# A change to a kernel

A Trainium2 kernel in raw Bass. Each change is traced through the code before it is run; then its result is given, and at the end why.

## The inputs

From the reference program:

~~~python
D_MODEL = 1024
BATCH = 1
SEQ = 512
DEPTH = 2
N_MIXERS = 2
N_NSA_LAYERS = (DEPTH + 1) // 2
N_RG_LAYERS = DEPTH // 2
EPS = 1e-6
NSA_HEADS = 16
NSA_GROUPS = 4
NSA_HPG = NSA_HEADS // NSA_GROUPS
HEAD_DIM = 64
CMP_STRIDE = 16
CMP_BLOCK = 2 * CMP_STRIDE
CMP_HIDDEN = 256
SEL_BLOCK = 64
SEL_TOP_N = 8
WINDOW = 512
Q_BLOCK = 128
N_BRANCH = 3
Q_DIM = NSA_HEADS * HEAD_DIM
KV_DIM = NSA_GROUPS * HEAD_DIM
NSA_IN = Q_DIM + 6 * KV_DIM + N_BRANCH * NSA_HEADS
RNN_WIDTH = 1408
RNN_BLOCKS = 16
RNN_BLOCK_W = RNN_WIDTH // RNN_BLOCKS
CONV_WIDTH = 4
RG_C = 8.0
FFN_HIDDEN = ((8 * D_MODEL // 3 + 255) // 256) * 256
N_ATTN_LAYERS = (DEPTH + 1) // 2
N_RWKV_LAYERS = DEPTH // 2
DA_HEADS = 8
DA_HEAD_DIM = D_MODEL // (2 * DA_HEADS)
DA_QBLOCK = 128
RMS_EPS = 1e-5
RW_HEAD = 64
RW_HEADS = D_MODEL // RW_HEAD
RW_DECAY_LORA = max(32, int(round(1.8 * D_MODEL ** 0.5 / 32)) * 32)
RW_AAA_LORA = max(32, int(round(1.8 * D_MODEL ** 0.5 / 32)) * 32)
RW_GN_EPS = 64e-5
def setup_inputs(seed=0):
    out = dict(first_inputs(seed))
    for name, value in second_inputs(seed + 1).items():
        if name != "x":
            out[name + "_2"] = value
    return out
def setup_inputs(seed=0):
    import zlib
    import numpy as np
    out = dict(_drawn_inputs(seed))
    spreads = {}
    factors = {'nsa_cmp_pos': 3.14,
     'nsa_q_gain': 5.862,
     'nsa_k_gain': 5.378,
     'rg_b_a': 8.0,
     'rg_b_x': 8.0,
     'attn_subln_g_2': 6.655,
     'rw_w1_2': 8.0,
     'rw_w2_2': 8.0,
     'rw_a0_2': 5.053,
     'rw_k_k_2': 7.627,
     'rw_k_a_2': 5.778,
     'rw_lnx_g_2': 21.73,
     'rw_lnx_b_2': 25.229,
     'moe_rg_b_2': 4.776,
     'moe_re_b_2': 6.945}
    for name, (base, spread) in spreads.items():
        noise = np.random.default_rng([zlib.crc32(name.encode()), seed]).standard_normal(out[name].shape)
        drawn = base * np.exp(spread * noise) if base else spread * noise
        out[name] = __import__('jax').numpy.asarray(drawn.astype(out[name].dtype))
    for name, factor in factors.items():
        out[name] = (out[name] * factor).astype(out[name].dtype)
    return out
~~~

## The kernel

This version passes the check below. Parts that the changes do not touch are left out, as marked.

~~~python
import math
from contextlib import ExitStack
import concourse.bass as bass
from concourse import mybir
F32 = mybir.dt.float32
F32R = mybir.dt.float32r
BF16 = mybir.dt.bfloat16
I32 = mybir.dt.int32
U32 = mybir.dt.uint32
P = 128
SEQ = 512
D = 1024
KD = D // P
# ... lines 14 to 16 left out
RNN = 1408
RB = 16
RW = RNN // RB
KR = RNN // P
# ... lines 21 to 28 left out
        self.eng, self.sem, self.n, self.base = eng, sem, 0, None
    def link(self, ins):
        self.n += 1
        ins.then_inc(self.sem, 1)
        self.eng.wait_ge(self.sem, self.n if self.base is None else self.base + self.n)
        return ins
# ... lines 35 to 62 left out
class EarlyWeights:
    def __init__(self, B, name, st, kt, cols, loads, tile=None, head=0, second=False, side="left"):
        self.B, self.head = B, head
# ... lines 66 to 73 left out
        if head:
            self.hi = st.enter_context(B.nc.sbuf_tensor(name + "_h0", [P, head, cols], F32R, side=side))
            self.lo = st.enter_context(B.nc.sbuf_tensor(name + "_l0", [P, head, cols], F32R, side=side))
# ... lines 77 to 83 left out
    def load(self, sp):
        for dst, src in self.loads:
            sp.dma_start(dst, src).then_inc(self.loaded, 16)
        if self.second is not None:
            for dst, src in self.second_loads:
                sp.dma_start(dst, src).then_inc(self.second_loaded, 16)
def dense(B, name, n, tiles, kt, kp, width, loads, x, act_body=None, dve_body=None, unrolled=False, xhi=None, xlo=None, is_split=False, pool_body=None, dve_head=None, norm=None, early=None, sp_tail=None, slots=None, coming=None):
    nc, ACT, ALU = B.nc, B.ACT, B.ALU
    with ExitStack() as st:
# ... lines 93 to 95 left out
        whi = st.enter_context(nc.sbuf_tensor(name + "_whi", [kp, 2, kt, tiles * width], F32R))
        wlo = st.enter_context(nc.sbuf_tensor(name + "_wlo", [kp, 2, kt, tiles * width], F32R))
# ... lines 98 to 101 left out
        ps = st.enter_context(nc.psum_tensor(name + "_ps", [P, 2 * tiles, SEQ], F32))
# ... lines 103 to 117 left out
        def _(sp):
            def load(i, slot, r):
                if early and is_first(i) or ahead and is_second(i):
                    return
                if not first(i):
                    sp.wait_ge(lo_done, i - 1)
                for dst, src in loads(slots[slot], i):
                    sp.dma_start(dst, src).then_inc(w_loaded[slot], 16)
# ... lines 126 to 135 left out
        def _(pe):
            def products(i, slot, r):
# ... lines 138 to 147 left out
                for o, k in order:
# ... lines 149 to 153 left out
                    high, low = whi[:, slot, k, cols], wlo[:, slot, k, cols]
                    if is_first(i) and k < head:
                        high, low = early.hi[:, k, cols], early.lo[:, k, cols]
# ... lines 157 to 210 left out
        def _(dve):
# ... lines 212 to 246 left out
            def split():
                if norm:
                    norm.ready_to_scale(dve)
                    for k in range(kt + 1):
                        if k < kt:
                            norm.scale(dve, k)
                        if k:
                            dve.wait_ge(x_hi_done, k)
                            norm.remainder(k - 1, xlo[:, k - 1], xhi[:, k - 1]).then_inc(x_split, 1)
# ... lines 256 to 262 left out
        last = B.nc.tensor.matmul(out[c * 32:(c + 1) * 32, 0:P], B.ones_d[:, 0:32], src[:, c * P:(c + 1) * P], start=(k == 0), stop=(k == KD - 1))
# ... lines 264 to 266 left out
        last = B.nc.tensor.matmul(out[:, c * P:(c + 1) * P], B.ident[:, 32 * c:32 * c + 1].broadcast_to([P, P]), rows, start=True, stop=True)
    return last
class RmsModulate:
    def __init__(self, B, name, st, gain, layer, part, scaled, rstd, summed_early=False):
        nc = B.nc
        self.summed_early = summed_early
        self.B, self.gain, self.layer, self.part, self.t, self.rstd = B, gain, layer, part, scaled, rstd
        self.coef = st.enter_context(nc.sbuf_tensor(name + "_coef", [P, KD], F32))
        self.ps = st.enter_context(nc.psum_tensor(name + "_ps", [P, SEQ], F32))
# ... lines 276 to 280 left out
    def square(self, act):
        B = self.B
        for k in self.on_act:
            B.nc.scalar.activation(self.t[:, k], B.xT[:, k], B.ACT.Square).then_inc(self.act_squared, 1)
    def square_rest(self, dve):
        B = self.B
# ... lines 287 to 289 left out
        B = self.B
# ... lines 291 to 301 left out
        B = self.B
# ... lines 303 to 305 left out
        B = self.B
# ... lines 307 to 309 left out
        B, ALU = self.B, self.B.ALU
        B.nc.vector.scalar_tensor_tensor(out=self.coef[:], in0=B.modT[:, self.layer, self.part + 1], scalar=1.0,
                                         in1=B.cols(self.gain, self.layer * KD, KD), op0=ALU.add, op1=ALU.mult).then_inc(self.coef_ready, 1)
# ... lines 313 to 319 left out
        B, ALU = self.B, self.B.ALU
        B.nc.vector.scalar_tensor_tensor(out=self.t[:, k], in0=B.xT[:, k], scalar=self.coef[:, k:k + 1], in1=self.ps[:],
                                         op0=ALU.mult, op1=ALU.mult).then_inc(self.scaled, 1)
    def remainder(self, k, xlo, xhi):
        B, ALU = self.B, self.B.ALU
        return B.nc.vector.scalar_tensor_tensor(out=xlo, in0=self.t[:, k], scalar=B.modT[:, self.layer, self.part, k:k + 1],
                                                in1=xhi.bitcast(F32), op0=ALU.add, op1=ALU.subtract)
def constants(B, norm, early):
    nc, A = B.nc, B.A
    ACT, ALU = B.ACT, B.ALU
    with ExitStack() as st:
        ps = st.enter_context(nc.psum_tensor("c_ps", [P, 7, 512], F32))
# ... lines 332 to 340 left out
        B.cmp_mask = st.enter_context(nc.sbuf_tensor("c_cmp_mask", [P, TC, 32], F32))
        B.router_loaded = nc.alloc_semaphore("router_loaded")
        B.ahead_loaded = [nc.alloc_semaphore(f"ahead_loaded{u}") for u in range(AHEAD)]
        B.y_dram = nc.dram_tensor("expert_rows", (ROOM * BLK, D), F32, kind="Internal").ap()
        pool_chain, turned, taken, masks_zero = B.sem("c_pool_chain"), B.sem("c_turned"), B.sem("c_taken"), B.sem("c_masks_zero")
        block = st.enter_context(nc.Block())
        B.vec = {}
# ... lines 348 to 368 left out
        def _(dve):
# ... lines 370 to 378 left out
            for u in range(4):
                dve.wait_ge(turned, u + 1)
                for q in range(2):
                    nc.vector.tensor_copy(B.xT[:, 2 * u + q], ps[:, (2 * u + q) % 4]).then_inc(taken, 1)
# ... lines 383 to 394 left out
        def _(act):
# ... lines 396 to 401 left out
            act.wait_ge(taken, KD)
# ... lines 403 to 434 left out
        def _(pe):
            pe.wait_ge(x_loaded, 16)
            pe.wait_ge(pool_chain, 2)
            for u in range(4):
                if u >= 2:
                    pe.wait_ge(taken, 2 * (u - 1))
# ... lines 441 to 464 left out
            pe.wait_ge(taken, KD)
# ... lines 466 to 469 left out
def add_mixed(B, layer, part, tiles=2):
# ... lines 471 to 477 left out
def ffn(B, layer, next_weights=None):
# ... lines 479 to 482 left out
    with ExitStack() as st:
# ... lines 484 to 492 left out
        early = EarlyWeights(B, f"ffn{layer}_out", st, KF, P, out_loads, out_first, head=KD)
        with ExitStack() as s2:
# ... lines 495 to 497 left out
            gated = s2.enter_context(nc.sbuf_tensor(f"ffn{layer}_silu", [P, 2, SEQ], F32))
# ... lines 499 to 503 left out
            def product(dve, i, slot, ps):
                nc.vector.tensor_tensor(h[:, slot], gated[:, slot], ps[:, 1], ALU.mult).then_inc(h_chain, 1)
                dve.wait_ge(h_chain, i * 2 + 1)
                row = lambda T: T[:, bass.ds(i, 1)].rearrange("p o t -> p (o t)")
                nc.vector.tensor_copy(row(hhi), h[:, slot]).then_inc(h_chain, 1)
# ... lines 509 to 518 left out
def nsa(B):
# ... lines 520 to 531 left out
    with ExitStack() as st:
# ... lines 533 to 540 left out
        early = EarlyWeights(B, "nsa_in", x_scope, KD, 2 * P, loads, head=7)
# ... lines 542 to 561 left out
        with ExitStack() as s2:
            whi_g = s2.enter_context(nc.sbuf_tensor("cp_whi_g", [P, KD, 48], F32R))
            wlo_g = s2.enter_context(nc.sbuf_tensor("cp_wlo_g", [P, KD, 48], F32R))
            gT = s2.enter_context(nc.sbuf_tensor("cp_gT", [48, SEQ], F32))
# ... lines 566 to 568 left out
            w1 = s2.enter_context(nc.sbuf_tensor("cp_w1", [P, 2, 16, 256], F32))
# ... lines 570 to 584 left out
            psH = s2.enter_context(nc.psum_tensor("cp_psH", [P, 2, 2, P], F32))
# ... lines 586 to 594 left out
            turned, v_taken, squared, summed, rooted, root_inverted, q_scaled, inverted = (B.sem("cp_" + s) for s in (
# ... lines 596 to 606 left out
            def _(pe):
# ... lines 608 to 642 left out
                for u in range(12):
                    pe.wait_ge(squared, u + 1)
# ... lines 645 to 683 left out
            def _(act):
                def square(u):
                    nc.scalar.activation(sq[:, u % 4], projT[:, HEADED[u]], ACT.Square).then_inc(squared, 1)
# ... lines 687 to 700 left out
                nc.scalar.activation(gT[:], psT[0:48], ACT.Sigmoid).then_inc(gate_done, 1)
# ... lines 702 to 710 left out
                nc.scalar.activation(ksq[:], psO[:, 0:4 * NC], ACT.Square).then_inc(keys_squared, 1)
# ... lines 712 to 719 left out
            def _(dve):
# ... lines 721 to 764 left out
                for h in range(2):
                    half = slice(h * HD, (h + 1) * HD)
# ... lines 767 to 780 left out
        early = EarlyWeights(B, "nsa_out", st, KD, 256, out_loads, head=KD // 2, second=True)
        nsa_attention(B, projT, kz, kcz, vnat, vcz, gates, ohi, olo, early)
        dense(B, "nsa_out", 4, 2, KD, P, P, out_loads, None, dve_body=add_mixed(B, 0, 2), xhi=ohi, xlo=olo, is_split=True, early=early, slots=(out_first[:], early.second[:]))
def nsa_attention(B, projT, kz, kcz, vnat, vcz, gates, ohi, olo, early):
# ... lines 785 to 792 left out
    with ExitStack() as st:
# ... lines 794 to 797 left out
        sums = sb("sums", [P, KEEP, 2])
# ... lines 799 to 809 left out
        taken = [B.sem(f"na_taken{h}") for h in range(2)]
        valued, hi_taken, out_taken = (B.sem("na_" + s) for s in ("valued", "hi_taken", "out_taken"))
        c_scored, c_shifted, c_exped, c_weighed, c_normed, c_turned, c_taken, c_valued, chain_sem = (
            B.sem("na_c_" + s) for s in ("scored", "shifted", "exped", "weighed", "normed", "turned", "taken", "valued", "chain"))
# ... lines 814 to 818 left out
        def _(sp):
            early.load(sp)
            for r, (layer, part) in enumerate(PARTS):
# ... lines 822 to 825 left out
        def _(pe):
            def scores(v):
# ... lines 828 to 831 left out
                for h in range(2):
                    half = slice(h * HD, (h + 1) * HD)
# ... lines 834 to 847 left out
            def turn(u):
                it, i, b = UNITS[u]
                pe.wait_ge(normed, u + 1)
                for h in range(2):
                    if u:
                        pe.wait_ge(taken[h], u)
# ... lines 854 to 856 left out
            def value(u):
                it, i, b = UNITS[u]
                for h in range(2):
                    pe.wait_ge(taken[h], u + 1)
# ... lines 861 to 877 left out
            def modulation_rows(r):
                pe.wait_ge(m_loaded, 16 * (r + 1))
                if r:
                    pe.wait_ge(m_added, r)
                for k in range(KD):
                    for t in range(4):
                        last = nc.tensor.matmul(psC[t * 32:(t + 1) * 32, 0:256], B.cond[:, k:k + 1].broadcast_to([P, 32]), modw[:, k, t * 256:(t + 1) * 256],
                                                start=(k == 0), stop=(k == KD - 1))
                last.then_inc(m_summed, 1)
# ... lines 887 to 894 left out
            for u in range(U):
# ... lines 896 to 906 left out
                if l == 3:
                    value_blocks(it)
                    if rounds_of[it] > 0:
                        modulation_rows(first_round[it])
# ... lines 911 to 916 left out
        def _(dve):
# ... lines 918 to 941 left out
            def take_turned(u):
# ... lines 943 to 946 left out
                V.tensor_copy(probT[:, u % 2, 1, 0:(i + 1) * P], psT[:, 1, 0:(i + 1) * P]).then_inc(taken[1], 1)
# ... lines 948 to 982 left out
        def _(act):
# ... lines 984 to 1000 left out
            def take_turned(u):
# ... lines 1002 to 1005 left out
                nc.scalar.activation(probT[:, u % 2, 0, 0:(i + 1) * P], psT[:, 0, 0:(i + 1) * P], ACT.Copy).then_inc(taken[0], 1)
# ... lines 1007 to 1036 left out
def rg_lru(B):
# ... lines 1038 to 1040 left out
    PAD = 3
    GROUP = 3
    with ExitStack() as st:
        yhi = st.enter_context(nc.sbuf_tensor("rg_yhi", [P, KR, SEQ], F32R))
        ylo = st.enter_context(nc.sbuf_tensor("rg_ylo", [P, KR, SEQ], F32R))
        came = st.enter_context(nc.sbuf_tensor("rg_came", [P, KD * 2 * P], F32))
        out_loads = lambda w, i: [(w[:, :, :], w_out[:, :, bass.ds(i * P, P)])]
        early = EarlyWeights(B, "rg_out", st, KR, P, out_loads, came[:, 0:KR * P].rearrange("p (k n) -> p k n", k=KR))
        scope = ExitStack()
        gT = scope.enter_context(nc.sbuf_tensor("rg_gT", [P, KR, SEQ], F32))
        conv = scope.enter_context(nc.sbuf_tensor("rg_conv", [P, KR, SEQ], F32))
        inner = scope.enter_context(nc.sbuf_tensor("rg_inner", [P, 2, SEQ], F32))
        decay = scope.enter_context(nc.sbuf_tensor("rg_decay", [P, 2, KR], F32))
        xhi = yhi[:, 0:KD]
        xlo = ylo[:, 0:KD]
        band = scope.enter_context(nc.sbuf_tensor("rg_band", [P, 2, (3 * KR - 2) * P], F32))
        x_scope = ExitStack()
        in_second = x_scope.enter_context(nc.sbuf_tensor("rg_in_w1", [P, KD, 2 * P], F32))
        raw = x_scope.enter_context(nc.sbuf_tensor("rg_raw", [P, 2, PAD + SEQ], F32))
        band_at = lambda t, j: (3 * t - 1 + (j - t + 1)) * P
        pieces = []
        for n in range(RB):
            at = n * RW
            while at < (n + 1) * RW:
                t = at // P
                end = min((t + 1) * P, (n + 1) * RW)
                pieces.append((n, t, at, end))
                at = end
        tanhed, gelued, convolved, conv_chain, cubed, band_zeroed, band_loaded = (
            B.sem("rg_" + s) for s in ("tanhed", "gelued", "convolved", "conv_chain", "cubed", "band_zeroed", "band_loaded"))
        def gelu_tanh(act, i):
            act.wait_ge(cubed, i + 1)
            nc.scalar.activation(inner[:, i % 2], inner[:, i % 2], ACT.Tanh, scale=math.sqrt(2.0 / math.pi)).then_inc(tanhed, 1)
        def gelu_product(dve, i):
            dve.wait_ge(tanhed, i + 1)
# ... lines 1076 to 1081 stand in the diff
            if i >= 2:
                act.wait_ge(gelued, i - 1)
            nc.scalar.activation(inner[:, slot], ps[:, 0], ACT.Square)
            if i >= 2:
                act.wait_ge(convolved, i - 1)
            else:
                act.wait_ge(conv_chain, 1)
            return nc.scalar.activation(raw[:, slot, PAD:], ps[:, 1], ACT.Copy)
        def convolve(dve, i, slot, ps):
# ... lines 1091 to 1104 stand in the diff
            pool.wait_ge(band_zeroed, 1)
            for g, name in enumerate(("rg_w_a", "rg_w_x")):
                for n, t, at, end in pieces:
                    c = band_at(t, t) + n * RW - t * P
                    pool.dma_start(band[at - t * P:end - t * P, g, c:c + RW], A[name][0, n, at - n * RW:end - n * RW, :]).then_inc(band_loaded, 16)
            pool.wait_ge(band_loaded, 16 * 2 * len(pieces))
        def pad(dve):
            nc.vector.memset(raw[:, :, 0:PAD], 0.0).then_inc(conv_chain, 1)
        dense(B, "rg_in", KR, 2, KD, P, P,
              lambda w, i: [(w[:, :, 0:P], w_in[:, :, i * P:(i + 1) * P]),
                            (w[:, :, P:2 * P], w_in[:, :, i * P + RNN:(i + 1) * P + RNN])],
              None, act_body=take, dve_body=convolve, xhi=xhi, xlo=xlo, unrolled=True, norm=RmsModulate(B, "n1_1", x_scope, "norm1_g", 1, 0, gT[:, 0:KD], conv[:, KR - 1]), pool_body=load_band, dve_head=pad, slots=(came[:].rearrange("p (k n) -> p k n", k=KD), in_second[:]))
        x_scope.close()
        with ExitStack() as s2:
            sb = lambda name, shape: s2.enter_context(nc.sbuf_tensor("rga_" + name, shape, F32))
            a = sb("a", [P, 2 * GROUP, SEQ])
            th = sb("th", [P, 2 * GROUP, SEQ])
            ig = sb("ig", [P, GROUP, SEQ])
            q = sb("q", [P, 2, SEQ])
            t = sb("t", [P, 6, KR])
            modw = sb("modw", [P, 2, 2 * D])
            ps = s2.enter_context(nc.psum_tensor("rga_ps", [P, 6, SEQ], F32))
# ... lines 1127 to 1129 left out
            modrow = inner
            ada_w = A["ada_w"][1].rearrange("(k p) n -> p k n", p=P)
            chain_sem, multiplied, gated, tanhed_a, lam_ready, lam_exp, decay_ready = (
                B.sem("rga_" + s) for s in ("chain", "multiplied", "gated", "tanhed", "lam_ready", "lam_exp", "decay_ready"))
            products, decayed, squared, widened, rooted, scanned, y_ready, y_split = (B.sem("rga_" + s) for s in (
                "products", "decayed", "squared", "widened", "rooted", "scanned", "y_ready", "y_split"))
# ... lines 1136 to 1147 stand in the diff
                def modulation_rows(m):
                    k, h = m // 2, m % 2
                    pe.wait_ge(m_loaded[h], 16 * (k + 1))
                    for t in range(4):
                        last = nc.tensor.matmul(ps_m[t * 32:(t + 1) * 32, h], B.cond[:, k:k + 1].broadcast_to([P, 32]), modw[:, h, t * 512:(t + 1) * 512],
                                                start=(k == 0), stop=(k == KD - 1))
                    last.then_inc(m_summed, 1)
                def turn_modulation():
                    pe.wait_ge(m_rowed, 1)
                    pe.wait_ge(gated, 2 * KR)
                    for h in range(2):
                        for j in range(4):
                            last = nc.tensor.transpose(ps[:, h, j * P:(j + 1) * P], modrow[:, h, j * P:(j + 1) * P], B.ident[:])
                    last.then_inc(m_turned, 1)
# ... lines 1162 to 1178 stand in the diff
                gelu_tanh(act, KR - 1)
# ... lines 1180 to 1188 stand in the diff
                def split(group):
                    for j in group:
                        act.wait_ge(y_ready, j + 1)
                        nc.scalar.activation(yhi[:, j], conv[:, j], ACT.Copy).then_inc(y_split, 1)
                for m, group in enumerate(groups):
# ... lines 1194 to 1223 stand in the diff
                            pool.wait_ge(widened, j - 1)
                        nc.gpsimd.tensor_tensor(q[:, j % 2], a[:, j % SL], a[:, j % SL], ALU.mult).then_inc(squared, 1)
            @block.vector
            def _(dve):
                chain = Chain(dve, chain_sem)
# ... lines 1229 to 1234 stand in the diff
                chain.link(nc.vector.reciprocal(t[:, 3], t[:, 3]))
                chain.link(nc.vector.tensor_tensor(t[:, 3], t[:, 3], t[:, 2], ALU.mult))
                chain.link(nc.vector.tensor_tensor(t[:, 4], t[:, 3], t[:, 3], ALU.mult))
                chain.link(nc.vector.tensor_scalar(t[:, 5], t[:, 4], 1.0 / 19.0, None, ALU.mult))
# ... lines 1239 to 1241 left out
                chain.link(nc.vector.tensor_scalar(t[:, 0], t[:, 0], 0.0, 8.0, ALU.max, ALU.mult))
                chain.link(nc.vector.scalar_tensor_tensor(out=decay[:, 0], in0=t[:, 5], scalar=16.0, in1=t[:, 0], op0=ALU.mult, op1=ALU.add))
                nc.vector.tensor_scalar(decay[:, 1], decay[:, 0], -1.0, None, ALU.mult).then_inc(decay_ready, 1)
                def split(group):
# ... lines 1246 to 1257 stand in the diff
                        chain.link(nc.vector.tensor_tensor(conv[:, j], conv[:, j], th[:, j % SL], ALU.mult))
# ... lines 1259 to 1265 stand in the diff
                    nc.vector.tensor_tensor(B.modT[:, 1, 2 + 2 * h:4 + 2 * h].rearrange("p a (h j) -> p (a h) j", j=4),
                                            ps[:, h].rearrange("p (j t x) -> p t j x", t=4, x=32)[:, :, :, 0],
                                            B.cols("ada_b", (8 + 2 * h) * KD, 2 * KD).rearrange("p (t j) -> p t j", j=4), ALU.add)
        scope.close()
        dense(B, "rg_out", KD, 1, KR, P, P,
              out_loads, None, dve_body=add_mixed(B, 1, 2, tiles=1), xhi=yhi, xlo=ylo, is_split=True, early=early)
ALPHA = (2 * 2) ** 0.25
def add_deepnorm(B):
    nc, ALU = B.nc, B.ALU
    def body(dve, i, slot, ps):
# ... lines 1276 to 1302 left out
def diff_attention(B, early_in, right):
# ... lines 1304 to 1307 left out
    N = KD * TC
    LAST = TC - 1
    with ExitStack() as st:
# ... lines 1311 to 1313 left out
        early = EarlyWeights(B, "da_out", st, KD, 256, out_loads, head=KD // 2)
        with ExitStack() as s2:
# ... lines 1316 to 1318 left out
            dense(B, "da_in", 12, 2, KD, P, P, qkv_loads(B), B.xT, early=early_in, slots=(early_in.w[:], odd[:]),
                  act_body=lambda i, slot, ps: nc.scalar.activation(projT[:, bass.ds(i * 2, 2)], ps, ACT.Copy, scale=SC if i < 4 else 1.0),
# ... lines 1321 to 1330 left out
            scored, maxed, exped, combined, turned, taken, valued, o_taken, squared, v_turned, v_taken = (B.sem("da_" + x) for x in (
                "scored", "maxed", "exped", "combined", "turned", "taken", "valued", "o_taken", "squared", "v_turned", "v_taken"))
# ... lines 1333 to 1342 left out
            def _(sp):
                early.load(sp)
# ... lines 1345 to 1349 left out
            def _(pe):
                def scores(v):
# ... lines 1352 to 1354 left out
                    for c in range(2):
                        h = slice(c * HD, (c + 1) * HD)
# ... lines 1357 to 1370 left out
                def turn(u):
                    pe.wait_ge(combined, u + 1)
                    if u >= 2:
                        pe.wait_ge(taken, u - 1)
# ... lines 1375 to 1377 left out
                def value(u):
                    n, i = u // TC, u % TC
                    pe.wait_ge(taken, u + 1)
# ... lines 1381 to 1415 left out
            def _(act):
# ... lines 1417 to 1428 left out
                def square(n):
# ... lines 1430 to 1432 left out
                    nc.scalar.activation(sq[:], onat[:, n], ACT.Square).then_inc(squared, 1)
                def root(half):
                    act.wait_ge(varied, half + 1)
                    part = slice(16 * half, 16 * half + 16)
# ... lines 1437 to 1444 left out
                for u in range(N):
# ... lines 1446 to 1451 left out
                    nc.scalar.activation(diffT[:, u % 2, 0:keys(u)], psT[:, u % 2, 0:keys(u)], ACT.Copy).then_inc(taken, 1)
# ... lines 1453 to 1466 left out
            def _(dve):
# ... lines 1468 to 1483 left out
                def sum_squares(n):
                    dve.wait_ge(squared, n + 1)
                    nc.vector.tensor_reduce(ssq[:, TC * n:TC * (n + 1)], sq[:], mybir.AxisListType.X, ALU.add).then_inc(summed, 1)
                def variances(half):
                    part = slice(16 * half, 16 * half + 16)
# ... lines 1489 to 1492 left out
                def factors(half):
                    part = slice(16 * half, 16 * half + 16)
# ... lines 1495 to 1540 left out
        B.ahead = [units[:, u] for u in range(AHEAD)]
        dense(B, "da_out", KD // 2, 2, KD, P, P,
              out_loads, None, dve_body=add_deepnorm(B), xhi=ohi, xlo=olo, is_split=True, early=early, sp_tail=lambda sp: ask_gate_and_up(B, sp, 0, B.ahead))
def norm_moe(B, layer, gain, bias, mixer=None):
    nc, A, ACT, ALU = B.nc, B.A, B.ACT, B.ALU
    N = f"moe{layer}_"
# ... lines 1547 to 1549 left out
    with ExitStack() as st:
# ... lines 1551 to 1555 left out
        with ExitStack() as s2:
# ... lines 1557 to 1564 left out
            before = sb(s2, "before", [P, P])
# ... lines 1566 to 1586 left out
            ps = s2.enter_context(nc.psum_tensor(N + "ps", [P, 8, 512], F32))
# ... lines 1588 to 1592 left out
            summed, mean_taken, averaged, centred, squared, varied, rooted, inverted, spreaded = (B.sem(N + s) for s in (
# ... lines 1594 to 1628 left out
            def _(sp):
                w_gu, w_down = A["moe_w_gu_2"], A["moe_w_down_2"]
                def load(u, e):
                    part = u % PARTS
                    if part == 2:
                        place = unit(u).rearrange("p (a m) n -> p a (m n)", a=2)
                        rows = w_down[layer][bass.ds(e, 1)].rearrange("o (a p m) n -> p (o a) (m n)", a=2, p=P)
                    else:
                        place = unit(u).rearrange("p k n -> p (k n)")
                        rows = w_gu[layer][bass.ds(e, 1), part * HID:(part + 1) * HID].rearrange("o (p k) n -> p (o k n)", p=P)
                    sp.dma_start(place, rows).then_inc(loaded[u % UNITS], 16)
# ... lines 1640 to 1661 left out
            def _(pe):
# ... lines 1663 to 1667 left out
                for k in range(KD):
                    pe.wait_ge(squared, k + 1)
# ... lines 1670 to 1700 left out
                nc.tensor.matmul(psR, before[:], both, start=True, stop=True).then_inc(ranked, 1)
# ... lines 1702 to 1752 left out
            def _(act):
                act.wait_ge(summed, 1)
                nc.scalar.activation(mean, psM[:, 0:P], ACT.Copy).then_inc(mean_taken, 1)
                for k in range(KD):
# ... lines 1757 to 1759 left out
                    nc.scalar.activation(sq[k % 2], B.xT[:, k], ACT.Square).then_inc(squared, 1)
# ... lines 1761 to 1917 left out
def combine_and_store(B, N, y_dram, dest, gate):
    nc, ACT, ALU = B.nc, B.ACT, B.ALU
    with ExitStack() as st:
# ... lines 1921 to 1925 left out
        ps = st.enter_context(nc.psum_tensor(N + "e_ps", [P, TC, D], F32))
        got = [[B.sem(f"{N}e_got{k}{c}") for c in range(TC)] for k in range(2)]
        rows_loaded, ident_ready, diag_ready, weighed, summed, centre_ready, squared, rooted, inverted, gained, scaled, biased, x_ordered, finished, stored = (
            B.sem(N + "e_" + x) for x in ("rows_loaded", "ident_ready", "diag_ready", "weighed", "summed", "centre_ready", "squared", "rooted", "inverted", "gained", "scaled", "biased", "x_ordered", "finished", "stored"))
        block = st.enter_context(nc.Block())
        one = lambda T, c: T[:, c:c + 1]
# ... lines 1932 to 1972 left out
        def _(act):
# ... lines 1974 to 1976 left out
            for c in range(TC):
                act.wait_ge(centre_ready, c + 1)
                if c:
                    act.wait_ge(squared, c)
                nc.scalar.activation(sq[:], yg[:, 1, c], ACT.Square, bias=one(less, c), accum_out=one(spare, c)).then_inc(squared, 1)
                act.wait_ge(squared, c + 1)
# ... lines 1983 to 1988 left out
        def _(dve):
# ... lines 1990 to 2002 left out
            def finish(c, parts):
                dve.wait_ge(rooted, c + 1)
                nc.vector.reciprocal(one(rstd, c), one(root, c)).then_inc(inverted, 1)
                if c < TC - 1:
                    return
                dve.wait_ge(inverted, c + 1)
                dve.wait_ge(gained, c + 1)
                n = D // parts
                for h in range(parts):
                    cols = slice(h * n, (h + 1) * n)
                    nc.vector.scalar_tensor_tensor(out=done[:, c, cols], in0=done[:, c, cols], scalar=one(rstd, c), in1=bias[:, cols], op0=ALU.mult, op1=ALU.add).then_inc(finished, 1)
# ... lines 2014 to 2023 left out
def rwkv_operands(B, dest, gate, AR, K, Bt, Vn, bonus, scale, l_dram, xt_dram, x_dram):
# ... lines 2025 to 2032 left out
    with ExitStack() as st:
# ... lines 2034 to 2055 left out
        ps = st.enter_context(nc.psum_tensor("ro_ps", [P, 8, SEQ], F32))
# ... lines 2057 to 2065 left out
        keyed, k_taken, squared, summed, rooted, inverted, spread = (B.sem("ro_" + x) for x in (
            "keyed", "k_taken", "squared", "summed", "rooted", "inverted", "spread"))
        differed, exped, bonused, bonus_summed, bonus_ready, r_taken, b_decayed, finished, decayed = (B.sem("ro_" + x) for x in (
# ... lines 2069 to 2082 left out
        x_taken, weighed, joined, centre_ready, row_squared, row_rooted, row_inverted, shift_ready, scaled, scaled_rest, turned, normed = (
            B.sem("ro_ln_" + x) for x in ("x_taken", "weighed", "joined", "centre_ready", "squared", "rooted", "inverted",
                                          "shift_ready", "scaled", "scaled_rest", "turned", "normed"))
        one = lambda T, c: T[:, c:c + 1]
        at = lambda c: slice(c * P, (c + 1) * P)
# ... lines 2088 to 2126 left out
        def _(pe):
            def inner(q):
                psH, weights = ((psHa, a1), (psHw, w1))[q]
# ... lines 2130 to 2362 left out
        def _(dve):
# ... lines 2364 to 2429 left out
            def finish(u):
                dve.wait_ge(spread, u + 1)
                link(nc.vector.tensor_tensor(At[:, u], At[:, u], psB[:, u % 2], ALU.mult))
                dve.wait_ge(b_decayed, u + 1)
                nc.vector.tensor_tensor(Bt[:, u], Bt[:, u], At[:, u], ALU.mult)
                nc.vector.scalar_tensor_tensor(out=At[:, u], in0=At[:, u], scalar=-1.0, in1=e2[:, u % 2], op0=ALU.mult, op1=ALU.mult).then_inc(finished, 1)
# ... lines 2436 to 2510 left out
        Bt = sb(st, "B", [P, KD, SEQ])
# ... lines 2512 to 2530 left out
        early = EarlyWeights(B, "rw_out", st, KD, 256, out_loads, tile=quarters(Bt)[:, 0], head=KD // 2)
        B.ahead = [AR[:, u].rearrange("p (k a) n -> p k (a n)", a=2) for u in range(AHEAD)]
# ... lines 2533 to 2535 left out
def rwkv_result(B, AR, K, Vn, bonus, mixed_g, g_w1, ohi, olo, early):
# ... lines 2537 to 2541 left out
    with ExitStack() as st:
        sb = lambda name, shape: st.enter_context(nc.sbuf_tensor("rwy_" + name, shape, F32))
        sums, rstd, gain = sb("sums", [P, 2, KD, NCH]), sb("rstd", [P, KD, NCH]), sb("gain", [P, KD, HD])
        sq = sb("sq", [P, 2, NCH, HD])
        w2, hid = sb("w2", [RP, 2, D]), sb("hid", [RP, 2, SEQ])
        ps = st.enter_context(nc.psum_tensor("rwy_ps", [P, 4, SEQ], F32))
        psO = st.enter_context(nc.psum_tensor("rwy_psO", [P, 2, SEQ], F32))
        psH = st.enter_context(nc.psum_tensor("rwy_psH", [RP, 2, SEQ], F32))
        sem = lambda name: B.sem("rwy_" + name)
        w2_loaded, gain_loaded, hidden, activated, produced, gate_taken = sem("w2_loaded"), sem("gain_loaded"), sem("hidden"), sem("activated"), sem("produced"), sem("gate_taken")
        summed, centred, squared, varied, rooted, chain_sem = sem("summed"), sem("centred"), sem("squared"), sem("varied"), sem("rooted"), sem("chain")
# ... lines 2553 to 2740 left out
def wkv(B, AR, K, Bt, Vn, scale, l_dram, xt_dram, x_dram, bonus, mixed_g, tmp, g_w1):
    nc, ACT, ALU = B.nc, B.ACT, B.ALU
    A, R = 0, 1
    PQ, N = 4, 2 * NCH
# ... lines 2745 to 2761 left out
        ps = st.enter_context(nc.psum_tensor("wkv_ps", [P, 8, SEQ], F32))
        sem = lambda name: B.sem("wkv_" + name)
# ... lines 2764 to 2989 left out
    B = Build()
    B.nc, B.A, B.out = nc, A, out
    B.ACT, B.ALU = mybir.ActivationFunctionType, mybir.AluOpType
    held = []
    def sem(name):
        held.append(nc.alloc_semaphore(name))
        return held[-1]
    B.sem = sem
# ... lines 2998 to 3001 left out
    B.recycle = recycle
# ... lines 3003 to 3017 left out
    B.upper_copies = ("nsa_q_gain", "nsa_k_gain")
    B.vector_rows = [t0, t1, t2, t3, [flat("ada_b")]]
    def cols(name, start=0, n=None):
        name = {"q_gain": "nsa_q_gain", "k_gain": "nsa_k_gain"}.get(name, name)
        tile, at, count = B.vec[name]
        n = count if n is None else n
        return B.vecT[:, tile * P + at + start:tile * P + at + start + n]
    B.cols = cols
    B.gate_col = lambda layer, part, k: B.modT[:, layer, part, bass.ds(k, 1)]
# ... lines 3027 to 3029 left out
        B.xT = sb("xT", [P, KD, SEQ])
        B.ident = sb("ident", [P, P])
        B.ones_d = sb("ones_d", [P, P])
        B.ones_p = sb("ones_p", [P, P])
        B.ones = sb("ones", [P, P])
        B.head_mean = sb("head_mean", [P, P])
        B.causal = sb("causal", [P, P])
        B.ident_b = sb("ident_b", [P, P], BF16)
        B.causal_b = sb("causal_b", [P, P], BF16)
        B.cmp_mask_b = sb("cmp_mask_b", [P, TC, 32], BF16)
        B.half_in = sb("half_in", [P, 12, 24])
        B.half_out = B.ident[0:24, 0:24].rearrange("r (u h) -> r u h", h=2).unsqueeze(3).broadcast_to([24, 12, 2, HD])
        B.vecT = sb("vecT", [P, NV * P])
        B.cond = sb("cond", [P, KD])
        B.modT = sb("modT", [P, 2, 6, KD])
        B.wr = sb("wr", [P, 2, KD, GROUPS + EXPERTS])
        B.br = sb("br", [1, 2, GROUPS + EXPERTS])
        B.eps_rms = sb("eps_rms", [P, 1])
        B.eps_ln = sb("eps_ln", [P, 1])
        B.eps_gn = sb("eps_gn", [P, 1])
# ... lines 3050 to 3080 left out
~~~

## The check

Each version is built for the chip and then run in the instruction-level simulator with its race detector on. The run must end, and the outputs must be finite and agree with the reference within bounds. A version can fail by a data race, a semaphore race, a deadlock, NaN or inf, wrong values, a read of memory that it has not written, or a refusal by the build. The simulator fills memory that was never written with NaN and refuses most reads of bytes that still belong to an earlier tile. The race detector takes semaphore waits and drains, with what follows from them, as order. Queue order serves between TensorE's matmuls and transposes, except in the row-tile case below; on another engine it does not order a compute instruction's write after an earlier compute instruction's read, whatever the distance. It also counts as data races, when nothing orders them, two engines on one PSUM bank and 32-partition quadrant, reads included; two matmuls from different row tiles of one tiling mode into one bank and quadrant; and two Pool instructions in which different Q7 cores both read or both write the same 16 partitions, the cores being counted from each operand's start partition. A wait on an engine's compute instruction covers its earlier compute instructions. Most reads of SBUF or PSUM bytes last written under another tensor's name are refused, padding included.

## Change 1, to the kernel above

~~~diff
--- before.py
+++ after.py
@@ -1076,6 +1076,14 @@
             nc.vector.scalar_tensor_tensor(out=gT[:, i], in0=inner[:, i % 2], scalar=1.0, in1=gT[:, i], op0=ALU.add, op1=ALU.mult).then_inc(gelued, 1)
         def take(i, slot, ps):
             act = nc.scalar
+            if i == KR - 1:
+                act.wait_ge(convolved, i - 1)
+                taken = nc.scalar.activation(raw[:, slot, PAD:], ps[:, 1], ACT.Copy)
+                gelu_tanh(act, i - 1)
+                nc.scalar.activation(gT[:, i], ps[:, 0], ACT.Copy)
+                act.wait_ge(gelued, i - 1)
+                nc.scalar.activation(inner[:, slot], ps[:, 0], ACT.Square)
+                return taken
             if i >= 1:
                 gelu_tanh(act, i - 1)
             nc.scalar.activation(gT[:, i], ps[:, 0], ACT.Copy)
@@ -1091,14 +1099,18 @@
             def link(k, ins):
                 ins.then_inc(conv_chain, 1)
                 dve.wait_ge(conv_chain, i * 4 + (k + 2))
-            if i >= 1:
+            if 1 <= i < KR - 1:
                 gelu_product(dve, i - 1)
             tap = lambda s: raw[:, slot, s:s + SEQ]
             link(0, nc.vector.tensor_scalar(conv[:, i], tap(0), B.cols("rg_conv_w", i, 1), B.cols("rg_conv_b", i, 1), ALU.mult, ALU.add))
             for s in (1, 2):
                 link(s, nc.vector.scalar_tensor_tensor(out=conv[:, i], in0=tap(s), scalar=B.cols("rg_conv_w", i + s * KR, 1), in1=conv[:, i], op0=ALU.mult, op1=ALU.add))
             nc.vector.scalar_tensor_tensor(out=conv[:, i], in0=tap(3), scalar=B.cols("rg_conv_w", i + 3 * KR, 1), in1=conv[:, i], op0=ALU.mult, op1=ALU.add).then_inc(convolved, 1)
-            link(3, nc.vector.tensor_scalar(inner[:, slot], inner[:, slot], 0.044715, 1.0, ALU.mult, ALU.add))
+            if i < KR - 1:
+                gelu_cube(dve, i, slot)
+        def gelu_cube(dve, i, slot):
+            nc.vector.tensor_scalar(inner[:, slot], inner[:, slot], 0.044715, 1.0, ALU.mult, ALU.add).then_inc(conv_chain, 1)
+            dve.wait_ge(conv_chain, i * 4 + 5)
             nc.vector.tensor_tensor(inner[:, slot], inner[:, slot], gT[:, i], ALU.mult).then_inc(cubed, 1)
         def load_band(pool):
             nc.gpsimd.memset(band[:], 0.0).then_inc(band_zeroed, 1)
@@ -1136,12 +1148,21 @@
             groups = [range(0, 3), range(3, 6), range(6, 9), range(9, KR)]
             block = s2.enter_context(nc.Block())
             SL = 2 * GROUP
+            paired = B.sem("rga_paired")
+            TOP, BOTTOM = slice(0, P // 2), slice(P // 2, P)
+            rows_asked = lambda j: 2 * KD if j == KR - 1 else j + (j + 1) // 2
+            def rows_meet(j):
+                before, behind = j * P % RW, RW - (j + 1) * P % RW
+                meet = before <= P // 2 and behind <= P // 2
+                assert meet or (RW - before <= P // 2 and RW - behind <= P // 2)
+                return meet
             @block.sync
             def _(sp):
-                early.load(sp)
                 for m in range(2 * KD):
                     if m >= 2:
                         sp.wait_ge(m_summed, m - 1)
+                    if m == 2:
+                        early.load(sp)
                     sp.dma_start(modw[:, m % 2], ada_w[:, m // 2, (1 + m % 2) * 2 * D:(2 + m % 2) * 2 * D]).then_inc(m_loaded[m % 2], 16)
             @block.tensor
             def _(pe):
@@ -1162,17 +1183,34 @@
                 for j in range(KR):
                     if j >= 3:
                         pe.wait_ge(gated, 2 * (j - 2))
-                    near = [u for u in (j - 1, j, j + 1) if 0 <= u < KR]
-                    for g in range(2):
-                        for u in near:
-                            at = band_at(u, j)
-                            last = nc.tensor.matmul(ps[:, 2 * (j % 3) + g], band[:, g, at:at + P], conv[:, u], start=(u == near[0]), stop=(u == near[-1]))
-                        last.then_inc(multiplied, 1)
-                    if 3 <= j < KR - 1:
-                        modulation_rows(2 * (j - 3))
-                        modulation_rows(2 * (j - 3) + 1)
-                for m in range(2 * (KR - 4), 2 * KD):
-                    modulation_rows(m)
+                    into = lambda g: ps[:, 2 * (j % 3) + g]
+                    weights = lambda g, u: band[:, g, band_at(u, j):band_at(u, j) + P]
+                    own = lambda g, start: nc.tensor.matmul(into(g), weights(g, j), conv[:, j], start=start, stop=False)
+                    own(0, True)
+                    if j in (0, KR - 1):
+                        own(1, True)
+                        u = 1 if j == 0 else j - 1
+                        for g in range(2):
+                            last = nc.tensor.matmul(into(g), weights(g, u), conv[:, u], start=False, stop=True)
+                    elif rows_meet(j):
+                        for g in range(2):
+                            if g:
+                                own(1, False)
+                                pe.wait_ge(paired, 2 * ((j + 1) // 2))
+                            low = nc.tensor.matmul(into(g), weights(g, j - 1)[BOTTOM], conv[BOTTOM, j - 1], start=False, stop=(g == 1))
+                            last = nc.tensor.matmul(into(1 - g), weights(1 - g, j + 1)[TOP], conv[TOP, j + 1], start=(g == 0), stop=(g == 1))
+                            if g == 0:
+                                low.then_inc(paired, 1)
+                                last.then_inc(paired, 1)
+                    else:
+                        own(1, True)
+                        for g in range(2):
+                            nc.tensor.matmul(into(g)[TOP], weights(g, j - 1)[:, TOP], conv[:, j - 1], start=False, stop=True)
+                            last = nc.tensor.matmul(into(g)[BOTTOM], weights(g, j + 1)[:, BOTTOM], conv[:, j + 1], start=False, stop=True)
+                    last.then_inc(multiplied, 1)
+                    if j:
+                        for m in range(rows_asked(j - 1), rows_asked(j)):
+                            modulation_rows(m)
                 turn_modulation()
             @block.scalar
             def _(act):
@@ -1180,9 +1218,11 @@
                 act.wait_ge(lam_ready, 1)
                 nc.scalar.activation(t[:, 2], t[:, 1], ACT.Exp, scale=-1.0).then_inc(lam_exp, 1)
                 act.wait_ge(decay_ready, 1)
-                def finish(group):
+                def decays(group):
+                    act.wait_ge(tanhed_a, group[-1] + 1)
                     for j in group:
                         nc.scalar.activation(a[:, j % SL], a[:, j % SL], ACT.Exp, scale=decay[:, 1, j:j + 1]).then_inc(decayed, 1)
+                def roots(group):
                     for j in group:
                         act.wait_ge(widened, j + 1)
                         nc.scalar.activation(th[:, j % SL], th[:, j % SL], ACT.Sqrt).then_inc(rooted, 1)
@@ -1194,30 +1234,34 @@
                     for j in group:
                         if j >= SL:
                             act.wait_ge(scanned, j - SL + 1)
-                        act.wait_ge(multiplied, 2 * j + 1)
+                        act.wait_ge(multiplied, j + 1)
                         nc.scalar.activation(a[:, j % SL], ps[:, 2 * (j % 3)], ACT.Sigmoid, bias=B.cols("rg_b_a", j, 1)).then_inc(gated, 1)
-                        act.wait_ge(multiplied, 2 * j + 2)
                         if j >= GROUP:
                             act.wait_ge(products, j - GROUP + 1)
                         nc.scalar.activation(ig[:, j % GROUP], ps[:, 2 * (j % 3) + 1], ACT.Sigmoid, bias=B.cols("rg_b_x", j, 1)).then_inc(gated, 1)
                         act.wait_ge(gated, 2 * j + 1)
                         nc.scalar.activation(th[:, j % SL], a[:, j % SL], ACT.Tanh, scale=decay[:, 0, j:j + 1]).then_inc(tanhed_a, 1)
-                    act.wait_ge(tanhed_a, group[-1] + 1)
+                    if m >= 2:
+                        split(groups[m - 2])
                     if m:
-                        split(groups[m - 1])
-                    finish(group)
+                        roots(groups[m - 1])
+                    decays(group)
                 act.wait_ge(m_summed, 2 * KD)
                 act.wait_ge(tanhed, KR)
                 act.wait_ge(gelued, KR)
                 nc.scalar.activation(modrow[:], ps_m[:], ACT.Copy).then_inc(m_rowed, 1)
+                roots(groups[-1])
+                split(groups[-2])
                 split(groups[-1])
             @block.gpsimd
             def _(pool):
                 for group in groups:
                     for j in group:
                         pool.wait_ge(gated, 2 * j + 2)
-                        pool.wait_ge(multiplied, min(2 * (j + 2), 2 * KR))
+                        pool.wait_ge(multiplied, min(j + 2, KR))
                         nc.gpsimd.tensor_tensor(conv[:, j], ig[:, j % GROUP], conv[:, j], ALU.mult).then_inc(products, 1)
+                    if group is groups[-1]:
+                        break
                     for j in group:
                         pool.wait_ge(decayed, j + 1)
                         if j >= 2:
@@ -1229,6 +1273,8 @@
                 lam = B.cols("rg_lam")
                 chain.link(nc.vector.tensor_scalar(t[:, 0], lam, -1.0, None, ALU.mult))
                 nc.vector.tensor_tensor(t[:, 1], t[:, 0], lam, ALU.max).then_inc(lam_ready, 1)
+                gelu_product(dve, KR - 2)
+                gelu_cube(dve, KR - 1, (KR - 1) % 2)
                 gelu_product(dve, KR - 1)
                 dve.wait_ge(lam_exp, 1)
                 chain.link(nc.vector.tensor_scalar(t[:, 3], t[:, 2], 2.0, None, ALU.add))
@@ -1246,12 +1292,7 @@
                     for j in group:
                         dve.wait_ge(y_split, j + 1)
                         nc.vector.tensor_tensor(ylo[:, j], conv[:, j], yhi[:, j].bitcast(F32), ALU.subtract)
-                for m, group in enumerate(groups):
-                    if m:
-                        split(groups[m - 1])
-                    for j in group:
-                        dve.wait_ge(squared, j + 1)
-                        nc.vector.scalar_tensor_tensor(out=th[:, j % SL], in0=q[:, j % 2], scalar=1.0, in1=th[:, j % SL], op0=ALU.add, op1=ALU.mult).then_inc(widened, 1)
+                def scans(group):
                     for j in group:
                         dve.wait_ge(rooted, j + 1)
                         dve.wait_ge(products, j + 1)
@@ -1259,7 +1300,22 @@
                         nc.vector.tensor_tensor_scan(conv[:, j], a[:, j % SL], conv[:, j], 0.0, ALU.mult, ALU.add).then_inc(scanned, 1)
                         dve.wait_ge(scanned, j + 1)
                         nc.vector.scalar_tensor_tensor(out=conv[:, j], in0=conv[:, j], scalar=0.5, in1=gT[:, j], op0=ALU.mult, op1=ALU.mult).then_inc(y_ready, 1)
+                for m, group in enumerate(groups):
+                    if m:
+                        scans(groups[m - 1])
+                    if m >= 2:
+                        split(groups[m - 2])
+                    if group is groups[-1]:
+                        for j in group:
+                            dve.wait_ge(decayed, j + 1)
+                            dve.wait_ge(widened, j - 1)
+                            nc.vector.tensor_tensor(q[:, j % 2], a[:, j % SL], a[:, j % SL], ALU.mult).then_inc(squared, 1)
+                    for j in group:
+                        dve.wait_ge(squared, j + 1)
+                        nc.vector.scalar_tensor_tensor(out=th[:, j % SL], in0=q[:, j % 2], scalar=1.0, in1=th[:, j % SL], op0=ALU.add, op1=ALU.mult).then_inc(widened, 1)
+                scans(groups[-1])
                 dve.wait_ge(y_ready, KR)
+                split(groups[-2])
                 split(groups[-1])
                 dve.wait_ge(m_turned, 1)
                 for h in range(2):
~~~

### Trace

1. The diff, hunk by hunk.
- H1: `take` for i = 10 copies `raw` first and returns that copy; touches `convolved`, `gelued`, `inner[:, 0]`, `gT[:, 10]`.
- H2: `convolve` skips `gelu_product(9)` and the cube at i = 10; new `gelu_cube` on `conv_chain`, `cubed`.
- H3: new `paired`, `rows_asked`, `rows_meet`; `early.load` moves to m = 2.
- H4: half-row and half-column matmuls into `ps` banks 2(j%3)+g; `multiplied` rises once per j.
- H5: `finish` becomes `decays` and `roots`.
- H6: ScalarE order lags by a group; Pool waits `multiplied` ≥ min(j+2, 11) and skips the last squares.
- H7: VectorE runs `gelu_product(9)`, `gelu_cube(10)` in the second block.
- H8, H9: `scans`; VectorE writes `q` for j = 9, 10.

2. H1, i = 10, slot 0. `convolved` ≥ 9 covers the taps of i = 8 on `raw[:, 0]`. `gelu_tanh(9)` needs `cubed` ≥ 10, given by `convolve(9)`. The Square into `inner[:, 0]` needs `gelued` ≥ 9; products 0 to 8 run at i = 1 to 9, so 9 is reached, and product 8 is the last reader of that slot. The returned instruction is no longer the last on ScalarE. Does that free a reader too early? Besides its `B.cols` operands, `convolve(10)` now touches only `raw` and `conv[:, 10]`, and no tile follows to overwrite `ps`. The lines of `dense` that use the return value are left out.

3. H2, H7, counts. `conv_chain`: 1 from `pad`, 4 for each of i = 0 to 9 gives 41, three links at i = 10 give 44, the late cube gives 45 = 10·4+5. `gelu_product(9)` waits `tanhed` ≥ 10, raised in `take(10)`. The cube raises `cubed` to 11, `gelu_tanh(10)` raises `tanhed` to 11, product 10 raises `gelued` to 11. The `modrow` write keeps `act.wait_ge(gelued, KR)`, which covers the cube's earlier accesses to `inner`. The cube reads `inner[:, 0]` and `gT[:, 10]` across the block boundary; the block's closing order is not among the printed lines.

4. `rows_meet`, as (before, behind): j=1 (40, 8), 2 (80, 56), 3 (32, 16), 4 (72, 64), 5 (24, 24), 6 (64, 72), 7 (16, 32), 8 (56, 80), 9 (8, 40). Odd j meet. For even j, 88 minus each gives (8, 32), (16, 24), (24, 16), (32, 8), all ≤ 64, so the assert holds. For odd j the straddling block fills the last `before` rows of tile j−1 (inside BOTTOM) and the first `behind` rows of tile j+1 (inside TOP); the dropped rows of `band` are zeros from the memset. For even j tile j−1 feeds the first 88−before outputs (TOP) and tile j+1 the last 88−behind (BOTTOM). The sums are unchanged.

5. Flags at j = 1, banks 2 and 3. Bank 2: `own(0, True)`, BOTTOM rows of tile 0, TOP rows of tile 2. Bank 3: TOP rows of tile 2 with `start=(g == 0)` true and a 128-partition output, then `own(1, False)`, then BOTTOM rows of tile 0. Each bank gets one start, first, and three terms. The Trainium skill, "PSUM — Partial Sum Buffer", says a start clears only its own bank, so the start in bank 3 leaves bank 2 accumulating. For even j both banks start over all four quadrants, and the half-width matmuls land on partitions 0 and 64 where the bits are set.

6. Row tiles. Can BOTTOM and TOP meet in one bank? In round g = 0 BOTTOM writes bank 2 and TOP bank 3; in round 1 they swap. Both round-0 matmuls increment `paired`, and `pe.wait_ge(paired, 2 * ((j + 1) // 2))` asks 2, 4, 6, 8, 10 for j = 1, 3, 5, 7, 9, which is the running total. The `own` matmuls use all 128 rows, a different tiling mode, and rest on queue order. Banks 2, 3 are next written at j = 4 behind `gated` ≥ 4, which follows `multiplied` ≥ 2. The Trainium skill, "TensorE: Matmul & The Clock Gate", states that matmuls end in program order, so the one increment on `last` also covers `low`. Stationary and moving operands both start at partition 64 for BOTTOM, 0 for TOP.

7. `multiplied` ends at 11. ScalarE waits j+1 before either bank is read. Pool overwrites `conv[:, j]` after min(j+2, 11), when tile j+1, its last TensorE reader, is done; j = 10 waits 11.

8. `rows_asked` for j = 0 to 10: 0, 2, 3, 5, 6, 8, 9, 11, 12, 14, 16. Rows 0 to 15 each run once in order, so `m_summed` reaches 16. SP waits `m_summed` ≥ 1 at m = 2, met after j = 1, then loads `came`, which nothing else printed in this block touches.

9. Deadlock, by group.
- m = 0: gates 0–2, decays; Pool product 2 needs `multiplied` 4, TensorE j = 3 needs `gated` 2; squares and widenings alternate up to `widened` 3.
- m = 1: gates 3–5 need `products` 1–3; `roots(0)` needs `widened` 3; `scans(0)` follows; Pool square 5 needs `widened` 4, which comes after `scans(0)`.
- m = 2: gates 6–8 need `scanned` 1–3, which need `products` 1–3 and `roots(0)`, issued in m = 1; `split(0)` needs `y_ready` 3; `roots(1)` needs `widened` 6.
- m = 3: gates 9, 10 need `scanned` 4, 5 from `scans(1)` after `roots(1)`, and `products` 7, 8, needing `multiplied` 8, 9. `roots(2)` needs `widened` 9, issued after `scans(1)` and `split(0)`.
- Tail: the `modrow` copy needs `m_summed` 16, reached after j = 10, which needs `gated` 16; then `roots(3)`, `scans(3)`, the splits. `turn_modulation` needs `gated` 22.
Every wait points backwards in this order.

10. Slot reuse. `a[:, 3]` and `th[:, 3]` at j = 9 wait `scanned` ≥ 4; scan 3 follows the multiply by `th`, the Sqrt, the widening and the square, so all old readers are covered. The Exp in place on `a` keeps `tanhed_a` ≥ `group[-1] + 1`, moved into `decays`. VectorE's `q[:, 1]` at j = 9 waits `widened` ≥ 8, the read by widening 7; `q[:, 0]` at j = 10 waits 9, widening 8. Both wait `decayed` before reading `a`.

11. `squared` now has two writers. Pool gives 1 to 9 and breaks; VectorE waited for 9 in m = 2 before it issues increments 10 and 11, so each value has a single source. The lagging VectorE `split` reads `conv` and `yhi` after `y_split` ≥ j+1, which follows `y_ready`; `y_split` rises in order 1 to 11.

12. No fault follows from the printed lines: counts agree, flags give the same sums, and no cycle appears. The riskiest new access is the pair of opposite row tiles entering one bank, closed by the `paired` wait; next is `own(1, False)` entering bank 3 behind the TOP matmul on queue order alone, which the stated rule on tiling modes allows. The version should pass.

Verdict before the run: it passes the check (chance of passing: 85 in 100).

### Result

The version passed the check.

## Why change 1 passed

A near version failed with a data race:

~~~text
PsumBankConflict: PSUM bank conflict (core 0): PE WRITE(rga_ps) and the earlier PE WRITE(rga_ps) both use PSUM bank 3, partitions 0-31, and nothing orders them: the earlier instruction is PE instruction #4470 and engine PE is only synchronized with PE instructions through #4462. PSUM collision: two Tensor Engine matmuls from different row tiles (stationary operands at SBUF partitions 0 and 64, tiling mode 64x128) write the same PSUM bank quadrant (partitions 0-127 and 0-127) without ordering. The PE array runs different row tiles of one tiling mode concurrently; on trn2 this is NRT error 1004 (PSUM_COLLISION) at 4 or more fp32 columns per matmul and silently wrong sums at 1-2 columns.
[cut]
~~~

From that version to this one (the hunks that bear on the fault; 2 others are left out):

~~~diff
--- before.py
+++ after.py
@@ -1149,4 +1149,5 @@
             block = s2.enter_context(nc.Block())
             SL = 2 * GROUP
+            paired = B.sem("rga_paired")
             TOP, BOTTOM = slice(0, P // 2), slice(P // 2, P)
             rows_asked = lambda j: 2 * KD if j == KR - 1 else j + (j + 1) // 2
@@ -1193,10 +1195,17 @@
                     elif rows_meet(j):
                         for g in range(2):
-                            nc.tensor.matmul(into(g), weights(g, j - 1)[BOTTOM], conv[BOTTOM, j - 1], start=False, stop=(g == 1))
-                            last = nc.tensor.matmul(into(1 - g), weights(1 - g, j + 1)[TOP], conv[TOP, j + 1], start=False, stop=(g == 1))
+                            if g:
+                                own(1, False)
+                                pe.wait_ge(paired, 2 * ((j + 1) // 2))
+                            low = nc.tensor.matmul(into(g), weights(g, j - 1)[BOTTOM], conv[BOTTOM, j - 1], start=False, stop=(g == 1))
+                            last = nc.tensor.matmul(into(1 - g), weights(1 - g, j + 1)[TOP], conv[TOP, j + 1], start=(g == 0), stop=(g == 1))
+                            if g == 0:
+                                low.then_inc(paired, 1)
+                                last.then_inc(paired, 1)
                     else:
+                        own(1, True)
                         for g in range(2):
-                            nc.tensor.matmul(into(g)[0:32], weights(g, j - 1)[:, 0:32], conv[:, j - 1], start=False, stop=True)
-                            last = nc.tensor.matmul(into(g)[P - 32:P], weights(g, j + 1)[:, P - 32:P], conv[:, j + 1], start=False, stop=True)
+                            nc.tensor.matmul(into(g)[TOP], weights(g, j - 1)[:, TOP], conv[:, j - 1], start=False, stop=True)
+                            last = nc.tensor.matmul(into(g)[BOTTOM], weights(g, j + 1)[:, BOTTOM], conv[:, j + 1], start=False, stop=True)
                     last.then_inc(multiplied, 1)
                     if j:
~~~

The tightest place is the `rows_meet(j)` branch, for j = 1, 3, 5, 7, 9. At j = 1, round g = 0 sends BOTTOM rows into `ps[:, 2]` and TOP rows into `ps[:, 3]`; round g = 1 swaps them, so each bank receives both row tiles over all 128 output partitions. The deciding rule stands in the check's statement, in the message and in the Trainium skill, "PSUM — Partial Sum Buffer": matmuls from different row tiles of one tiling mode may not write one bank and quadrant at once, and software must order them. Queue order does not.

The near version ran both rounds with no wait. The message reports two writes to `rga_ps`, stationary operands at partitions 0 and 64, tiling mode 64x128, bank 3: likely the TOP matmul of round 0 and the BOTTOM matmul of round 1. It gives no j; j = 1 is likely, as the first such trip.

The passing version increments `paired` on both `low` and `last` of round 0 and holds round 1 with `pe.wait_ge(paired, 2 * ((j + 1) // 2))`, which asks 2, 4, 6, 8, 10, the running total. The start flag of the second bank moved to the TOP matmul, `start=(g == 0)`, so `own(1, False)` accumulates. The kernel before the change had no half-row matmuls here. Behaviour on a chip: not run.

The trace in hindsight. The forecast was right. Step 6 decided it: it found the swap of BOTTOM and TOP between two banks and matched the `paired` wait to the totals 2, 4, 6, 8, 10, the line whose absence failed the near version. Step 2 rested on left-out lines of `dense` that use the instruction returned by `take`; step 3 rested on the unprinted order at the block boundary for `inner[:, 0]` and `gT[:, 10]`. The pass settles both for the simulator. It also shows that the detector accepts `own(1, False)` behind the TOP matmul on queue order, the second doubt of step 12; on a chip that pair is not run.

To carry over. When a change splits a matmul's contraction rows into partition halves, list per trip which PSUM bank each half writes, and check that a semaphore wait with the right running count, or an explicit drain, separates two different halves of one tiling mode entering the same bank and quadrant.
